# A change to a kernel

A Trainium2 kernel in Tile. Each change is traced through the code before it is run; then its result is given, and at the end why.

## The inputs

From the reference program:

~~~python
D_MODEL = 2048
BATCH = 1
SEQ = 256
DEPTH = 2
GRID_W = 64
MIX_WIDTH = D_MODEL
DIFF_HEADS = 8
DIFF_QK_DIM = MIX_WIDTH // (4 * DIFF_HEADS)
DIFF_V_DIM = 2 * DIFF_QK_DIM
DIFF_W = DIFF_HEADS * DIFF_V_DIM
NA_HEADS = 8
NA_HEAD_DIM = MIX_WIDTH // (2 * NA_HEADS)
NA_W = NA_HEADS * NA_HEAD_DIM
NA_WIN_ROWS = 8
NA_WIN_COLS = 16
IN_COLS = 3 * DIFF_W + 3 * NA_W
D_FF = 4 * D_MODEL
ROPE_THETA = 10000.0
EPS = 1e-6
Q_BLOCK = 128
kernel_name = "hybrid_diffattn_natten_encoder"
_drawn_inputs = setup_inputs
def setup_inputs(seed: int = 0) -> dict:
    key = jax.random.key(seed)
    ks = jax.random.split(key, 15)
    f32 = jnp.float32
    nrm = lambda k, shape, sc: jax.random.normal(k, shape, f32) * sc
    return {
        "x": nrm(ks[0], (BATCH, SEQ, D_MODEL), 1.0),
        "attn_norm": 1.0 + nrm(ks[1], (DEPTH, D_MODEL), 0.05),
        "w_in": nrm(ks[2], (DEPTH, D_MODEL, IN_COLS), D_MODEL ** -0.5),
        "lambda_q1": nrm(ks[3], (DEPTH, DIFF_QK_DIM), 0.1),
        "lambda_k1": nrm(ks[4], (DEPTH, DIFF_QK_DIM), 0.1),
        "lambda_q2": nrm(ks[5], (DEPTH, DIFF_QK_DIM), 0.1),
        "lambda_k2": nrm(ks[6], (DEPTH, DIFF_QK_DIM), 0.1),
        "diff_subln": 1.0 + nrm(ks[7], (DEPTH, DIFF_V_DIM), 0.05),
        "na_norm": 1.0 + nrm(ks[8], (DEPTH, NA_W), 0.05),
        "na_rpb": nrm(ks[9], (DEPTH, NA_HEADS, 2 * NA_WIN_ROWS - 1, 2 * NA_WIN_COLS - 1), 0.1),
        "w_out": nrm(ks[10], (DEPTH, MIX_WIDTH, D_MODEL), MIX_WIDTH ** -0.5),
        "mlp_norm": 1.0 + nrm(ks[11], (DEPTH, D_MODEL), 0.05),
        "w_mlp_in": nrm(ks[12], (DEPTH, D_MODEL, D_FF), D_MODEL ** -0.5),
        "w_mlp_out": nrm(ks[13], (DEPTH, D_FF, D_MODEL), D_FF ** -0.5),
        "final_norm": 1.0 + nrm(ks[14], (D_MODEL,), 0.05),
    }
def setup_inputs(seed=0):
    import zlib
    import numpy as np
    out = dict(_drawn_inputs(seed))
    spreads = {}
    factors = {}
    for name, (base, spread) in spreads.items():
        noise = np.random.default_rng([zlib.crc32(name.encode()), seed]).standard_normal(out[name].shape)
        drawn = base * np.exp(spread * noise) if base else spread * noise
        out[name] = __import__('jax').numpy.asarray(drawn.astype(out[name].dtype))
    for name, factor in factors.items():
        out[name] = (out[name] * factor).astype(out[name].dtype)
    return out
~~~

## The kernel

This version passes the check below.

~~~python
import math
from contextlib import ExitStack
import numpy as np
import concourse.bacc as bacc
import concourse.bass as bass
import concourse.tile as tile
from concourse import mybir
from concourse.bass_utils import run_bass_kernel_spmd
F32 = mybir.dt.float32
F32R = mybir.dt.float32r
AF = mybir.ActivationFunctionType
ALU = mybir.AluOpType
AX = mybir.AxisListType
PSUM = bass.MemoryType.PSUM
P = 128
D = 2048
S = 256
NT = S // P
DEPTH = 2
GRID_W = 64
HEADS = 8
QKD = 64
HD = 128
HALF = 1024
D_FF = 8192
KR = S // GRID_W
WIN_R, WIN_C = 8, 16
RPB_C = 2 * WIN_C - 1
RPB_HEAD = (2 * WIN_R - 1) * RPB_C
EPS = 1e-6
NK = D // P
NB = 512
NEG = -1.0e30
RUN = 5 * RPB_C + GRID_W
RPB_FIRST = RPB_HEAD - 1 - (10 * RPB_C + GRID_W - 1 + WIN_C - 1)
N_CHUNK = 4
F_PER_CHUNK = D_FF // P // N_CHUNK
SLABS = 48 + 16 + 64 + 64
IN_BLOCKS = [0, 2, 4, 1, 3, 5, 6, 8, 10, 7, 9, 11]
def body(ctx, tc, x, x_t, w, gains_in, gains_o, final_g, lam_in, rpb, ident_in, rope_in, mask_in, out):
    nc = tc.nc
    const = ctx.enter_context(tc.tile_pool(name="const", bufs=1))
    wp = ctx.enter_context(tc.tile_pool(name="wp", bufs=1))
    act = ctx.enter_context(tc.tile_pool(name="act", bufs=1))
    work = ctx.enter_context(tc.tile_pool(name="work", bufs=2))
    small = ctx.enter_context(tc.tile_pool(name="small", bufs=4))
    ps = ctx.enter_context(tc.tile_pool(name="ps", bufs=2, space=PSUM))
    gin = const.tile([P, 2 * DEPTH, NK], F32, name="gin")
    nc.scalar.dma_start(gin, gains_in)
    ident = const.tile([P, P], F32, name="ident")
    rope = const.tile([P, NT, 4, QKD], F32, name="rope")
    negmask = const.tile([P, GRID_W], F32, name="negmask")
    go = const.tile([P, DEPTH, HEADS + 1], F32, name="go")
    lam_sb = const.tile([P, DEPTH, 4, QKD], F32, name="lam_sb")
    xs = [const.tile([P, D], F32, name=f"x{t}") for t in range(NT)]
    def stream(dst, src):
        tc.keep_in_program_order(nc.sync.dma_start(dst, src))
    def load_constants(s):
        if s == 1:
            stream(ident, ident_in)
            stream(rope, rope_in)
        if 1 <= s <= NT:
            stream(xs[s - 1], x[(s - 1) * P:s * P, :])
        if s == 3:
            nc.scalar.dma_start(lam_sb, bass.AP(tensor=lam_in.tensor, offset=lam_in.offset,
                                                ap=[[0, P], [1, DEPTH * 4 * QKD]]))
            nc.scalar.dma_start(go, gains_o)
            nc.scalar.dma_start(negmask, mask_in)
    mhalf = const.tile([P, HEADS], F32, name="mhalf")
    nc.vector.memset(mhalf, -0.5)
    slab_no = [0]
    def next_slab():
        i = slab_no[0]
        slab_no[0] += 1
        raw = wp.tile([P, 2048], F32, name="raw", tag="raw", bufs=3)
        if i == 0:
            stream(raw[:, :1024], w[i, :, :1024])
            stream(raw[:, 1024:], w[i, :, 1024:])
        else:
            stream(raw, w[i])
        parts = []
        for h in range(2):
            hi = wp.tile([P, 1024], F32R, name="whi", tag="whi", bufs=4)
            lo = wp.tile([P, 1024], F32R, name="wlo", tag="wlo", bufs=4)
            step = NB if i == 0 else 1024
            for c in range(0, 1024, step):
                r = raw[:, h * 1024 + c:h * 1024 + c + step]
                nc.scalar.activation(hi[:, c:c + step], r, AF.Copy)
                nc.vector.tensor_sub(lo[:, c:c + step], r, hi[:, c:c + step].bitcast(F32))
            parts.append((hi, lo))
        return parts
    def split(dst_hi, dst_lo, src, scale):
        nc.scalar.activation(dst_hi, src, AF.Copy, scale=scale)
        nc.vector.scalar_tensor_tensor(dst_lo, src, scale, dst_hi.bitcast(F32),
                                       op0=ALU.mult, op1=ALU.subtract)
    def block_product(n_k, operand, before=None, split_tail=0):
        acc = [ps.tile([P, NB], F32, name="acc", tag="acc", bufs=4) for _ in range(NT)]
        parts = []
        todo = []
        def one(k, t):
            hi, lo = parts[k // 2]
            c0 = (k % 2) * NB
            a = operand(k)
            wh, wl = hi[:, c0:c0 + NB], lo[:, c0:c0 + NB]
            ah, al = a[:, 0, t * P:(t + 1) * P], a[:, 1, t * P:(t + 1) * P]
            nc.tensor.matmul(acc[t], ah, wh, start=k == 0, stop=False)
            nc.tensor.matmul(acc[t], al, wh, start=False, stop=False)
            nc.tensor.matmul(acc[t], ah, wl, start=False, stop=k == n_k - 1)
        n_s = n_k // 4
        for s in range(n_s):
            if before is not None:
                before(s)
            parts += next_slab()
            todo += range(4 * s, 4 * s + 4)
            if s < n_s - split_tail:
                for k in todo:
                    for t in range(NT):
                        one(k, t)
                todo = []
        for t in range(NT):
            for k in todo:
                one(k, t)
        return acc
    def rms_scale(ss, n, width):
        v = small.tile([P, n], F32, name="v")
        nc.gpsimd.tensor_scalar(v, ss, 1.0 / width, EPS, op0=ALU.mult, op1=ALU.add)
        r = small.tile([P, n], F32, name="r")
        nc.gpsimd.tensor_tensor(r, v, mhalf[:, :n], op=ALU.pow)
        return r
    class Norm:
        def __init__(self, gain):
            self.gain = gain
            self.h_t = [None] * NK
            self.ss = [small.tile([P, 4], F32, name="ss", bufs=6) for _ in range(NT)]
            self._r = [None] * NT
        def squares(self, n, t):
            junk = work.tile([P, NB], F32, name="junk", tag="tmp", bufs=3)
            nc.scalar.activation(junk, xs[t][:, n * NB:(n + 1) * NB], AF.Square,
                                 accum_out=self.ss[t][:, n:n + 1])
        def store(self, k, src):
            h = act.tile([P, 2, S], F32R, name="hT", tag="hT", bufs=NK)
            split(h[:, 0], h[:, 1], src, gin[:, self.gain, k:k + 1])
            self.h_t[k] = h
        def take(self, n):
            for t in range(NT):
                self.squares(n, t)
            for k in range(4 * n, 4 * n + 4):
                pt = ps.tile([P, S], F32, name="tp", tag="tp", bufs=2)
                for t in range(NT):
                    nc.tensor.transpose(pt[:, t * P:(t + 1) * P], xs[t][:, k * P:(k + 1) * P], ident)
                self.store(k, pt)
        def scale(self, t):
            if self._r[t] is None:
                tot = small.tile([P, 1], F32, name="tot")
                nc.vector.reduce_sum(tot, self.ss[t], axis=AX.X)
                self._r[t] = rms_scale(tot, 1, D)
            return self._r[t]
    def to_sbuf_rope(acc, r, which):
        dst = act.tile([P, 4, S], F32, name="qkT", tag="A", bufs=13)
        for t in range(NT):
            nat = work.tile([P, NB], F32, name="nat", tag="nat", bufs=4)
            tmp = work.tile([P, NB], F32, name="tmp", tag="tmp", bufs=3)
            a3 = acc[t].rearrange("p (g d) -> p g d", d=QKD)
            n3, t3 = nat.rearrange("p (g d) -> p g d", d=QKD), tmp.rearrange("p (g d) -> p g d", d=QKD)
            G, H2 = NB // QKD, QKD // 2
            cos, sin = rope[:, t, 2 * which, :], rope[:, t, 2 * which + 1, :]
            nc.vector.scalar_tensor_tensor(n3, a3, r[t], cos[:, None, :].to_broadcast([P, G, QKD]),
                                           op0=ALU.mult, op1=ALU.mult)
            nc.vector.scalar_tensor_tensor(t3[:, :, :H2], a3[:, :, H2:], r[t],
                                           sin[:, None, :H2].to_broadcast([P, G, H2]),
                                           op0=ALU.mult, op1=ALU.mult)
            nc.vector.scalar_tensor_tensor(t3[:, :, H2:], a3[:, :, :H2], r[t],
                                           sin[:, None, H2:].to_broadcast([P, G, H2]),
                                           op0=ALU.mult, op1=ALU.mult)
            nc.gpsimd.tensor_tensor(nat, nat, tmp, op=ALU.add)
            transpose_heads(dst, nat, t)
        return dst
    def transpose_heads(dst, nat, t):
        pt = ps.tile([P, 4, P], F32, name="tp", tag="tp", bufs=2)
        for j in range(4):
            nc.tensor.transpose(pt[:, j, :], nat[:, j * P:(j + 1) * P], ident)
        nc.scalar.activation(dst[:, :, t * P:(t + 1) * P], pt, AF.Copy)
    def to_sbuf_plain(acc, r):
        dst = act.tile([P, 4, S], F32, name="qkT", tag="A", bufs=13)
        for t in range(NT):
            nat = work.tile([P, NB], F32, name="nat", tag="nat", bufs=4)
            nc.scalar.activation(nat, acc[t], AF.Copy, scale=r[t])
            transpose_heads(dst, nat, t)
        return dst
    def to_sbuf_v(acc, r):
        v = act.tile([P, NT, NB], F32, name="v", tag="A", bufs=13)
        for t in range(NT):
            nc.scalar.activation(v[:, t, :], acc[t], AF.Copy, scale=r[t])
        return v
    def weights_times_v(pr, v, j):
        pw = ps.tile([P, NT, S], F32, name="tp", tag="tp", bufs=2)
        for t in range(NT):
            for kt in range(NT):
                nc.tensor.transpose(pw[:, kt, t * P:(t + 1) * P], pr[:, t, kt * P:(kt + 1) * P], ident)
        wt = work.tile([P, NT, S], F32, name="wT", tag="wT")
        nc.scalar.activation(wt, pw, AF.Copy)
        po = ps.tile([P, NT, HD], F32, name="tp", tag="tp", bufs=2)
        for t in range(NT):
            for kt in range(NT):
                nc.tensor.matmul(po[:, t, :], wt[:, kt, t * P:(t + 1) * P], v[:, kt, j * HD:(j + 1) * HD],
                                 start=kt == 0, stop=kt == NT - 1)
        return po
    def to_mix(po, scale, gain):
        o = work.tile([P, NT, HD], F32, name="o", tag="o", bufs=4)
        for t in range(NT):
            nc.vector.tensor_scalar(o[:, t, :], po[:, t, :], scale[:, t:t + 1], None, op0=ALU.mult)
        pt = ps.tile([P, S], F32, name="tp", tag="tp", bufs=2)
        for t in range(NT):
            nc.tensor.transpose(pt[:, t * P:(t + 1) * P], o[:, t, :], ident)
        m = act.tile([P, 2, 2, S], F32R, name="mix", tag="A", bufs=13) if mix_half[0] is None else mix_half[0]
        i = 0 if mix_half[0] is None else 1
        mix_half[0] = m if i == 0 else None
        split(m[:, i, 0], m[:, i, 1], pt, gain)
        return m[:, i]
    mix_half = [None]
    def diff_head(q, k, v, j, nlam, gsub):
        neg = small.tile([P, 2, NT], F32, name="neg")
        sm = small.tile([P, 2, NT], F32, name="sm")
        pr = []
        sc = [ps.tile([P, NT, S], F32, name="sc", tag="sc", bufs=2) for _ in range(2)]
        for t in range(NT):
            for m in range(2):
                nc.tensor.matmul(sc[m][:, t, :], q[m * QKD:(m + 1) * QKD, j, t * P:(t + 1) * P],
                                 k[m * QKD:(m + 1) * QKD, j, :], start=True, stop=True)
        for m in range(2):
            nc.vector.tensor_reduce(neg[:, m, :], sc[m], axis=AX.X, op=ALU.max, negate=True)
            p = work.tile([P, NT, S], F32, name="pr", tag="pr", bufs=4)
            for t in range(NT):
                nc.scalar.activation(p[:, t, :], sc[m][:, t, :], AF.Exp, bias=neg[:, m, t:t + 1],
                                     accum_out=sm[:, m, t:t + 1])
            pr.append(p)
        rs = small.tile([P, 2, NT], F32, name="rs")
        nc.vector.reciprocal(rs, sm)
        c = small.tile([P, NT], F32, name="c")
        nc.vector.scalar_tensor_tensor(c, sm[:, 0, :], nlam, rs[:, 1, :], op0=ALU.mult, op1=ALU.mult)
        wd = work.tile([P, NT, S], F32, name="wd", tag="wd")
        for t in range(NT):
            nc.vector.scalar_tensor_tensor(wd[:, t, :], pr[1][:, t, :], c[:, t:t + 1], pr[0][:, t, :],
                                           op0=ALU.mult, op1=ALU.add)
        po = weights_times_v(wd, v, j)
        ss = small.tile([P, NT], F32, name="sso")
        for t in range(NT):
            junk = work.tile([P, HD], F32, name="junk", tag="junk", bufs=1)
            nc.scalar.activation(junk, po[:, t, :], AF.Square, scale=rs[:, 0, t:t + 1],
                                 accum_out=ss[:, t:t + 1])
        r = rms_scale(ss, NT, HD)
        comb = small.tile([P, NT], F32, name="comb")
        nc.gpsimd.tensor_tensor(comb, r, rs[:, 0, :], op=ALU.mult)
        return to_mix(po, comb, gsub)
    def na_head(q, k, v, j, h, table, ss_na, gain):
        bias = work.tile([P, 6, GRID_W], F32, name="bias", tag="bias")
        th = table[:, h, :]
        windows = bass.AP(tensor=th.tensor, offset=th.offset + RUN - 1,
                          ap=[list(th.ap[0]), [-RPB_C, 6], [-1, GRID_W]])
        nc.gpsimd.tensor_tensor(bias, windows, negmask[:, None, :].to_broadcast([P, 6, GRID_W]), op=ALU.add)
        sc = ps.tile([P, NT, S], F32, name="sc", tag="sc", bufs=2)
        for t in range(NT):
            nc.tensor.matmul(sc[:, t, :], q[:, j, t * P:(t + 1) * P], k[:, j, :], start=True, stop=True)
        sb = work.tile([P, NT, S], F32, name="wd", tag="wd")
        for t in range(NT):
            nc.vector.scalar_tensor_tensor(sb[:, t, :], sc[:, t, :], HD ** -0.5,
                                           bias[:, 2 - 2 * t:6 - 2 * t, :].rearrange("p a b -> p (a b)"),
                                           op0=ALU.mult, op1=ALU.add)
        neg = small.tile([P, NT], F32, name="neg")
        nc.vector.tensor_reduce(neg, sb, axis=AX.X, op=ALU.max, negate=True)
        pr = work.tile([P, NT, S], F32, name="pr", tag="pr", bufs=4)
        sm = small.tile([P, NT], F32, name="sm")
        for t in range(NT):
            nc.scalar.activation(pr[:, t, :], sb[:, t, :], AF.Exp, bias=neg[:, t:t + 1],
                                 accum_out=sm[:, t:t + 1])
        rs = small.tile([P, NT], F32, name="rs")
        nc.vector.reciprocal(rs, sm)
        po = weights_times_v(pr, v, j)
        for t in range(NT):
            junk = work.tile([P, HD], F32, name="junk", tag="junk", bufs=1)
            nc.scalar.activation(junk, po[:, t, :], AF.Square, scale=rs[:, t:t + 1],
                                 accum_out=ss_na[t][:, h:h + 1])
        return to_mix(po, rs, gain)
    def residual(acc, n, scale):
        for t in range(NT):
            sl = xs[t][:, n * NB:(n + 1) * NB]
            if scale is None:
                nc.vector.tensor_add(sl, acc[t], sl)
            else:
                nc.vector.scalar_tensor_tensor(sl, acc[t], scale[t], sl, op0=ALU.mult, op1=ALU.add)
    norm = Norm(0)
    def prologue(s):
        st = act.tile([P, 4, S], F32, name="xT", tag="A", bufs=13)
        stream(st, x_t[s])
        for k in range(4):
            norm.store(4 * s + k, st[:, k, :])
    for l in range(DEPTH):
        if l == 0:
            first = [block_product(NK, norm.h_t.__getitem__, before=b) for b in (prologue, load_constants)]
            for t in range(NT):
                for n in range(4):
                    norm.squares(n, t)
        lam_init = 0.8 - 0.6 * math.exp(-0.3 * l)
        prod = small.tile([P, 2, QKD], F32, name="prod", bufs=1)
        nc.gpsimd.tensor_tensor(prod, lam_sb[:, l, 0:4:2, :], lam_sb[:, l, 1:4:2, :], op=ALU.mult)
        dots = small.tile([P, 2], F32, name="dots", bufs=1)
        nc.vector.reduce_sum(dots, prod, axis=AX.X)
        ex = small.tile([P, 2], F32, name="ex", bufs=1)
        nc.scalar.activation(ex, dots, AF.Exp)
        nlam = small.tile([P, 1], F32, name="nlam", bufs=2)
        nc.vector.scalar_tensor_tensor(nlam, ex[:, 1:2], -lam_init, ex[:, 0:1], op0=ALU.add, op1=ALU.subtract)
        gsub = small.tile([P, 1], F32, name="gsub", bufs=2)
        nc.vector.tensor_scalar(gsub, go[:, l, HEADS:HEADS + 1], 1.0 - lam_init, None, op0=ALU.mult)
        table = act.tile([P, HEADS, RUN + 1], F32, name="table", tag="table", bufs=1)
        for rr in range(P // GRID_W):
            src = bass.AP(tensor=rpb.tensor,
                          offset=rpb.offset + l * HEADS * RPB_HEAD + RPB_FIRST + rr * RPB_C,
                          ap=[[1, GRID_W], [RPB_HEAD, HEADS], [1, RUN]])
            nc.scalar.dma_start(table[rr * GRID_W:(rr + 1) * GRID_W, :, :RUN], src)
        r = [norm.scale(t) for t in range(NT)]
        h_t = norm.h_t
        mix = [None] * (2 * HEADS)
        ss_na = [small.tile([P, HEADS], F32, name="ssna", bufs=2) for _ in range(NT)]
        for i in range(0, 12, 3):
            b, diff = (i // 3) % 2, i < 6
            qk = []
            for w_ in range(2):
                acc = first[w_] if l == i == 0 else block_product(NK, h_t.__getitem__)
                qk.append(to_sbuf_rope(acc, r, w_) if diff else to_sbuf_plain(acc, r))
            q, k = qk
            v = to_sbuf_v(block_product(NK, h_t.__getitem__), r)
            for j in range(4):
                h = 4 * b + j
                if diff:
                    mix[h] = diff_head(q, k, v, j, nlam, gsub)
                else:
                    mix[HEADS + h] = na_head(q, k, v, j, h, table, ss_na, go[:, l, h:h + 1])
        for n in range(4):
            residual(block_product(HEADS, mix.__getitem__), n, None)
        r_na = []
        for t in range(NT):
            tot = small.tile([P, 1], F32, name="tot")
            nc.vector.reduce_sum(tot, ss_na[t], axis=AX.X)
            r_na.append(rms_scale(tot, 1, HALF))
        norm = Norm(2 * l + 1)
        for n in range(4):
            residual(block_product(HEADS, lambda kk: mix[HEADS + kk]), n, r_na)
            norm.take(n)
        r = [norm.scale(t) for t in range(NT)]
        r2 = []
        for t in range(NT):
            rr2 = small.tile([P, 1], F32, name="rr2")
            nc.gpsimd.tensor_tensor(rr2, r[t], r[t], op=ALU.mult)
            r2.append(rr2)
        h_t = norm.h_t
        last = l == DEPTH - 1
        if last:
            gb = [act.tile([P, HALF], F32, name="gb", tag="A", bufs=13) for _ in range(2)]
            for i, g in enumerate(gb):
                nc.scalar.dma_start(g, bass.AP(tensor=final_g.tensor, offset=final_g.offset + i * HALF,
                                               ap=[[0, P], [1, HALF]]))
            xg = []
        nxt = Norm(2 * l + 2) if not last else Norm(0)
        for c in range(N_CHUNK):
            us = []
            for f in range(F_PER_CHUNK):
                parts = next_slab()
                acc = ps.tile([P, S], F32, name="accu", tag="acc", bufs=4)
                for k in range(NK):
                    hi, lo = parts[k // 8]
                    wh, wl = hi[:, (k % 8) * P:(k % 8 + 1) * P], lo[:, (k % 8) * P:(k % 8 + 1) * P]
                    nc.tensor.matmul(acc, wh, h_t[k][:, 0], start=k == 0, stop=False)
                    nc.tensor.matmul(acc, wh, h_t[k][:, 1], start=False, stop=False)
                    nc.tensor.matmul(acc, wl, h_t[k][:, 0], start=False, stop=k == NK - 1)
                rl = work.tile([P, S], F32, name="rl", tag="o", bufs=4)
                nc.scalar.activation(rl, acc, AF.Relu)
                u2 = work.tile([P, S], F32, name="u2", tag="o", bufs=4)
                nc.vector.tensor_mul(u2, acc, rl)
                if f % 2 == 0:
                    pair = act.tile([P, 2, 2, S], F32R, name="u2T", tag="A", bufs=13)
                split(pair[:, f % 2, 0], pair[:, f % 2, 1], u2, 1.0)
                us.append(pair[:, f % 2])
            for n in range(4):
                end = last and c == N_CHUNK - 1 and n == 3
                residual(block_product(F_PER_CHUNK, us.__getitem__, split_tail=2 if end else 0), n, r2)
                if c == N_CHUNK - 1:
                    if last:
                        for t in range(NT):
                            nxt.squares(n, t)
                            y = act.tile([P, NB], F32, name="xg", tag="hT", bufs=NK)
                            nc.vector.tensor_mul(y, xs[t][:, n * NB:(n + 1) * NB],
                                                 gb[n // 2][:, n % 2 * NB:(n % 2 + 1) * NB])
                            xg.append(y)
                    else:
                        nxt.take(n)
        norm = nxt
    for t in range(NT):
        r = norm.scale(t)
        for n in (3, 0, 1, 2):
            y = xg[NT * n + t]
            if n % 2:
                nc.scalar.activation(y, y, AF.Copy, scale=r)
            else:
                nc.vector.tensor_scalar(y, y, r, None, op0=ALU.mult)
            (nc.scalar if n % 2 else nc.sync).dma_start(out[t * P:(t + 1) * P, n * NB:(n + 1) * NB], y)
def _rope_tables():
    inv = (1.0 / (np.float32(10000.0) ** (np.arange(0, QKD, 2, dtype=np.float32) / np.float32(QKD)))).astype(np.float32)
    ang = np.arange(S, dtype=np.float32)[:, None] * inv[None, :]
    c, s = np.cos(ang).astype(np.float32), np.sin(ang).astype(np.float32)
    cos, sin = np.concatenate([c, c], 1), np.concatenate([-s, s], 1)
    scale = np.float32(QKD ** -0.5)
    tab = np.stack([cos * scale, sin * scale, cos, sin], 1).astype(np.float32)
    return np.ascontiguousarray(tab.reshape(NT, P, 4, QKD).transpose(1, 0, 2, 3))
def _window_mask():
    c = np.arange(GRID_W)
    cs = np.clip(c - WIN_C // 2, 0, GRID_W - WIN_C)
    kc = np.arange(GRID_W)
    ok = (kc[None, :] >= cs[:, None]) & (kc[None, :] < cs[:, None] + WIN_C)
    m = np.where(ok, 0.0, NEG).astype(np.float32)
    return np.concatenate([m, m], 0)
def _pack_weights(w_in, w_out, w_mlp_in, w_mlp_out):
    slabs = np.empty((DEPTH, SLABS, P, 2048), np.float32)
    def moving(a):
        K, N = a.shape
        a = a.reshape(K // NB, 4, P, N // NB, NB).transpose(3, 0, 2, 1, 4)
        return a.reshape(N // NB, K // NB, P, 2048)
    for l in range(DEPTH):
        at = 0
        def put(a):
            nonlocal at
            slabs[l, at:at + len(a)] = a
            at += len(a)
        put(moving(w_in[l])[IN_BLOCKS].reshape(-1, P, 2048))
        put(moving(w_out[l][:HALF]).reshape(-1, P, 2048))
        put(moving(w_out[l][HALF:]).reshape(-1, P, 2048))
        stat = w_mlp_in[l].reshape(NK, P, D_FF // P, P).transpose(2, 1, 0, 3).reshape(-1, P, 2048)
        for c in range(N_CHUNK):
            put(stat[c * F_PER_CHUNK:(c + 1) * F_PER_CHUNK])
            rows = D_FF // N_CHUNK
            put(moving(w_mlp_out[l][c * rows:(c + 1) * rows]).reshape(-1, P, 2048))
        assert at == SLABS
    return slabs.reshape(DEPTH * SLABS, P, 2048)
def kernel(**inputs):
    a = {k: np.asarray(v) for k, v in inputs.items()}
    x = np.ascontiguousarray(a["x"].reshape(S, D))
    def columns(g):
        return g.reshape(-1, P).T
    gains_in = np.stack([columns(a[n][l]) for l in range(DEPTH) for n in ("attn_norm", "mlp_norm")], 1)
    gains_o = np.stack([np.concatenate([columns(a["na_norm"][l]), columns(a["diff_subln"][l])], 1)
                        for l in range(DEPTH)], 1)
    lam = np.stack([a[n] for n in ("lambda_q1", "lambda_k1", "lambda_q2", "lambda_k2")], 1)
    arrays = {
        "x": x,
        "x_t": np.ascontiguousarray(x.T.reshape(4, 4, P, S).transpose(0, 2, 1, 3)),
        "w": _pack_weights(a["w_in"], a["w_out"], a["w_mlp_in"], a["w_mlp_out"]),
        "gains_in": np.ascontiguousarray(gains_in),
        "gains_o": np.ascontiguousarray(gains_o),
        "final_g": np.ascontiguousarray(a["final_norm"]),
        "lam_in": np.ascontiguousarray(lam),
        "rpb": np.ascontiguousarray(a["na_rpb"][:, :, ::-1, ::-1]),
        "ident_in": np.eye(P, dtype=np.float32),
        "rope_in": _rope_tables(),
        "mask_in": _window_mask(),
    }
    nc = bacc.Bacc("TRN2", target_bir_lowering=False, num_devices=1)
    args = [nc.dram_tensor(f"in_{n}", v.shape, F32, kind="ExternalInput").ap() for n, v in arrays.items()]
    out = nc.dram_tensor("out", (S, D), F32, kind="ExternalOutput").ap()
    with tile.TileContext(nc, schedule_with_timeline_sim=True) as tc, ExitStack() as ctx:
        body(ctx, tc, *args, out)
    r = run_bass_kernel_spmd(nc, [{f"in_{n}": v for n, v in arrays.items()}], core_ids=[0])
    return r.results[0]["out"].reshape(1, S, D)
~~~

## The check

Each version is built for the chip and then run in the instruction-level simulator with its race detector on. The run must end, and the outputs must be finite and agree with the reference within bounds. A version can fail by a data race, a semaphore race, a deadlock, NaN or inf, wrong values, a read of memory that it has not written, or a refusal by the build. The simulator fills memory that was never written with NaN and refuses most reads of bytes that still belong to an earlier tile. Tile gives a tile its slot at its first write; tiles of one tag take their slots in the order in which the code first writes them, while other ready work may be reordered; a deadlock over slots is found when the kernel is built. The race detector takes semaphore waits and drains, with what follows from them, as order. Queue order serves between TensorE's matmuls and transposes, except in the row-tile case below; on another engine it does not order a compute instruction's write after an earlier compute instruction's read, whatever the distance. It also counts as data races, when nothing orders them, two engines on one PSUM bank and 32-partition quadrant, reads included; two matmuls from different row tiles of one tiling mode into one bank and quadrant; and two Pool instructions in which different Q7 cores both read or both write the same 16 partitions, the cores being counted from each operand's start partition. A wait on an engine's compute instruction covers its earlier compute instructions. Most reads of SBUF or PSUM bytes last written under another tensor's name are refused, padding included.

## Change 1, to the kernel above

~~~diff
--- before.py
+++ after.py
@@ -36,7 +36,8 @@
 N_CHUNK = 4
 F_PER_CHUNK = D_FF // P // N_CHUNK
 SLABS = 48 + 16 + 64 + 64
-IN_BLOCKS = [0, 2, 4, 1, 3, 5, 6, 8, 10, 7, 9, 11]
+DIFF_BLOCKS = [0, 2, 4, 1, 3, 5]
+NA_Q, NA_K, NA_V = 3 * HALF, 4 * HALF, 5 * HALF
 def body(ctx, tc, x, x_t, w, gains_in, gains_o, final_g, lam_in, rpb, ident_in, rope_in, mask_in, out):
     nc = tc.nc
     const = ctx.enter_context(tc.tile_pool(name="const", bufs=1))
@@ -68,6 +69,8 @@
             nc.scalar.dma_start(negmask, mask_in)
     mhalf = const.tile([P, HEADS], F32, name="mhalf")
     nc.vector.memset(mhalf, -0.5)
+    ones = const.tile([P, P], F32, name="ones")
+    nc.vector.memset(ones, 1.0)
     slab_no = [0]
     def next_slab():
         i = slab_no[0]
@@ -121,6 +124,16 @@
             for k in todo:
                 one(k, t)
         return acc
+    def stationary_product(h_t):
+        parts = next_slab()
+        acc = ps.tile([P, S], F32, name="accu", tag="acc", bufs=4)
+        for k in range(NK):
+            hi, lo = parts[k // 8]
+            wh, wl = hi[:, (k % 8) * P:(k % 8 + 1) * P], lo[:, (k % 8) * P:(k % 8 + 1) * P]
+            nc.tensor.matmul(acc, wh, h_t[k][:, 0], start=k == 0, stop=False)
+            nc.tensor.matmul(acc, wh, h_t[k][:, 1], start=False, stop=False)
+            nc.tensor.matmul(acc, wl, h_t[k][:, 0], start=False, stop=k == NK - 1)
+        return acc
     def rms_scale(ss, n, width):
         v = small.tile([P, n], F32, name="v")
         nc.gpsimd.tensor_scalar(v, ss, 1.0 / width, EPS, op0=ALU.mult, op1=ALU.add)
@@ -134,7 +147,7 @@
             self.ss = [small.tile([P, 4], F32, name="ss", bufs=6) for _ in range(NT)]
             self._r = [None] * NT
         def squares(self, n, t):
-            junk = work.tile([P, NB], F32, name="junk", tag="tmp", bufs=3)
+            junk = work.tile([P, NB], F32, name="junk", tag="tmp", bufs=2)
             nc.scalar.activation(junk, xs[t][:, n * NB:(n + 1) * NB], AF.Square,
                                  accum_out=self.ss[t][:, n:n + 1])
         def store(self, k, src):
@@ -156,10 +169,10 @@
                 self._r[t] = rms_scale(tot, 1, D)
             return self._r[t]
     def to_sbuf_rope(acc, r, which):
-        dst = act.tile([P, 4, S], F32, name="qkT", tag="A", bufs=13)
+        dst = act.tile([P, 4, S], F32, name="qkT", tag="A", bufs=12)
         for t in range(NT):
             nat = work.tile([P, NB], F32, name="nat", tag="nat", bufs=4)
-            tmp = work.tile([P, NB], F32, name="tmp", tag="tmp", bufs=3)
+            tmp = work.tile([P, NB], F32, name="tmp", tag="tmp", bufs=2)
             a3 = acc[t].rearrange("p (g d) -> p g d", d=QKD)
             n3, t3 = nat.rearrange("p (g d) -> p g d", d=QKD), tmp.rearrange("p (g d) -> p g d", d=QKD)
             G, H2 = NB // QKD, QKD // 2
@@ -180,24 +193,39 @@
         for j in range(4):
             nc.tensor.transpose(pt[:, j, :], nat[:, j * P:(j + 1) * P], ident)
         nc.scalar.activation(dst[:, :, t * P:(t + 1) * P], pt, AF.Copy)
-    def to_sbuf_plain(acc, r):
-        dst = act.tile([P, 4, S], F32, name="qkT", tag="A", bufs=13)
-        for t in range(NT):
-            nat = work.tile([P, NB], F32, name="nat", tag="nat", bufs=4)
-            nc.scalar.activation(nat, acc[t], AF.Copy, scale=r[t])
-            transpose_heads(dst, nat, t)
-        return dst
     def to_sbuf_v(acc, r):
-        v = act.tile([P, NT, NB], F32, name="v", tag="A", bufs=13)
+        v = act.tile([P, NT, NB], F32, name="v", tag="A", bufs=12)
         for t in range(NT):
             nc.scalar.activation(v[:, t, :], acc[t], AF.Copy, scale=r[t])
         return v
-    def weights_times_v(pr, v, j):
+    def to_sbuf_v_split(acc, r):
+        v = [act.tile([P, NT, NB], F32R, name="vs", tag="A", bufs=12) for _ in range(2)]
+        for t in range(NT):
+            split(v[0][:, t, :], v[1][:, t, :], acc[t], r[t])
+        return v
+    def split_plain(src, shape, tag, bufs):
+        hi, lo = (work.tile(shape, F32R, name="half", tag=tag, bufs=bufs) for _ in range(2))
+        nc.scalar.activation(hi, src, AF.Copy)
+        nc.vector.tensor_sub(lo, src, hi.bitcast(F32))
+        return hi, lo
+    def along_free(r):
+        pb = ps.tile([P, S], F32, name="tp", tag="tp", bufs=2)
+        for t in range(NT):
+            diag = work.tile([P, P], F32, name="diag", tag="o", bufs=4)
+            nc.vector.tensor_scalar(diag, ident, r[t], None, op0=ALU.mult)
+            nc.tensor.matmul(pb[:, t * P:(t + 1) * P], ones, diag, start=True, stop=True)
+        rb = work.tile([P, S], F32, name="rb", tag="rb", bufs=1)
+        nc.scalar.activation(rb, pb, AF.Copy)
+        return rb
+    def transposed_weights(pr):
         pw = ps.tile([P, NT, S], F32, name="tp", tag="tp", bufs=2)
         for t in range(NT):
             for kt in range(NT):
                 nc.tensor.transpose(pw[:, kt, t * P:(t + 1) * P], pr[:, t, kt * P:(kt + 1) * P], ident)
-        wt = work.tile([P, NT, S], F32, name="wT", tag="wT")
+        return pw
+    def weights_times_v(pr, v, j):
+        pw = transposed_weights(pr)
+        wt = work.tile([P, NT, S], F32, name="wT", tag="wT", bufs=4)
         nc.scalar.activation(wt, pw, AF.Copy)
         po = ps.tile([P, NT, HD], F32, name="tp", tag="tp", bufs=2)
         for t in range(NT):
@@ -212,10 +240,15 @@
         pt = ps.tile([P, S], F32, name="tp", tag="tp", bufs=2)
         for t in range(NT):
             nc.tensor.transpose(pt[:, t * P:(t + 1) * P], o[:, t, :], ident)
-        m = act.tile([P, 2, 2, S], F32R, name="mix", tag="A", bufs=13) if mix_half[0] is None else mix_half[0]
-        i = 0 if mix_half[0] is None else 1
-        mix_half[0] = m if i == 0 else None
-        split(m[:, i, 0], m[:, i, 1], pt, gain)
+        return split_mix(pt, gain)
+    def split_mix(src, gain):
+        m, mix_half[0] = mix_half[0], None
+        i = 1
+        if m is None:
+            m = act.tile([P, 2, 2, S], F32R, name="mix", tag="A", bufs=12)
+            mix_half[0] = m
+            i = 0
+        split(m[:, i, 0], m[:, i, 1], src, gain)
         return m[:, i]
     mix_half = [None]
     def diff_head(q, k, v, j, nlam, gsub):
@@ -252,7 +285,12 @@
         comb = small.tile([P, NT], F32, name="comb")
         nc.gpsimd.tensor_tensor(comb, r, rs[:, 0, :], op=ALU.mult)
         return to_mix(po, comb, gsub)
-    def na_head(q, k, v, j, h, table, ss_na, gain):
+    def na_head(h, h_t, v, rq, rb, table, gain, sq_sum):
+        q = split_plain(stationary_product(h_t), [P, S], "nat", 4)
+        acc = stationary_product(h_t)
+        kr = work.tile([P, S], F32, name="kr", tag="o", bufs=4)
+        nc.vector.tensor_mul(kr, acc, rb)
+        k = split_plain(kr, [P, S], "nat", 4)
         bias = work.tile([P, 6, GRID_W], F32, name="bias", tag="bias")
         th = table[:, h, :]
         windows = bass.AP(tensor=th.tensor, offset=th.offset + RUN - 1,
@@ -260,10 +298,13 @@
         nc.gpsimd.tensor_tensor(bias, windows, negmask[:, None, :].to_broadcast([P, 6, GRID_W]), op=ALU.add)
         sc = ps.tile([P, NT, S], F32, name="sc", tag="sc", bufs=2)
         for t in range(NT):
-            nc.tensor.matmul(sc[:, t, :], q[:, j, t * P:(t + 1) * P], k[:, j, :], start=True, stop=True)
+            ts = slice(t * P, (t + 1) * P)
+            nc.tensor.matmul(sc[:, t, :], q[0][:, ts], k[0], start=True, stop=False)
+            nc.tensor.matmul(sc[:, t, :], q[1][:, ts], k[0], start=False, stop=False)
+            nc.tensor.matmul(sc[:, t, :], q[0][:, ts], k[1], start=False, stop=True)
         sb = work.tile([P, NT, S], F32, name="wd", tag="wd")
         for t in range(NT):
-            nc.vector.scalar_tensor_tensor(sb[:, t, :], sc[:, t, :], HD ** -0.5,
+            nc.vector.scalar_tensor_tensor(sb[:, t, :], sc[:, t, :], rq[t],
                                            bias[:, 2 - 2 * t:6 - 2 * t, :].rearrange("p a b -> p (a b)"),
                                            op0=ALU.mult, op1=ALU.add)
         neg = small.tile([P, NT], F32, name="neg")
@@ -275,12 +316,23 @@
                                  accum_out=sm[:, t:t + 1])
         rs = small.tile([P, NT], F32, name="rs")
         nc.vector.reciprocal(rs, sm)
-        po = weights_times_v(pr, v, j)
-        for t in range(NT):
-            junk = work.tile([P, HD], F32, name="junk", tag="junk", bufs=1)
-            nc.scalar.activation(junk, po[:, t, :], AF.Square, scale=rs[:, t:t + 1],
-                                 accum_out=ss_na[t][:, h:h + 1])
-        return to_mix(po, rs, gain)
+        for t in range(NT):
+            nc.vector.tensor_scalar(pr[:, t, :], pr[:, t, :], rs[:, t:t + 1], None, op0=ALU.mult)
+        wt = split_plain(transposed_weights(pr), [P, NT, S], "wT", 4)
+        po = ps.tile([P, S], F32, name="tp", tag="tp", bufs=2)
+        j = h % 4
+        for kt in range(NT):
+            vh, vl = (part[:, kt, j * HD:(j + 1) * HD] for part in v)
+            nc.tensor.matmul(po, vh, wt[0][:, kt, :], start=kt == 0, stop=False)
+            nc.tensor.matmul(po, vl, wt[0][:, kt, :], start=False, stop=False)
+            nc.tensor.matmul(po, vh, wt[1][:, kt, :], start=False, stop=kt == NT - 1)
+        if h == 0:
+            nc.scalar.activation(sq_sum, po, AF.Square)
+        else:
+            sq = work.tile([P, S], F32, name="sq", tag="o", bufs=4)
+            nc.scalar.activation(sq, po, AF.Square)
+            nc.gpsimd.tensor_tensor(sq_sum, sq_sum, sq, op=ALU.add)
+        return split_mix(po, gain)
     def residual(acc, n, scale):
         for t in range(NT):
             sl = xs[t][:, n * NB:(n + 1) * NB]
@@ -290,7 +342,7 @@
                 nc.vector.scalar_tensor_tensor(sl, acc[t], scale[t], sl, op0=ALU.mult, op1=ALU.add)
     norm = Norm(0)
     def prologue(s):
-        st = act.tile([P, 4, S], F32, name="xT", tag="A", bufs=13)
+        st = act.tile([P, 4, S], F32, name="xT", tag="A", bufs=12)
         stream(st, x_t[s])
         for k in range(4):
             norm.store(4 * s + k, st[:, k, :])
@@ -320,27 +372,31 @@
         r = [norm.scale(t) for t in range(NT)]
         h_t = norm.h_t
         mix = [None] * (2 * HEADS)
-        ss_na = [small.tile([P, HEADS], F32, name="ssna", bufs=2) for _ in range(NT)]
-        for i in range(0, 12, 3):
-            b, diff = (i // 3) % 2, i < 6
+        for b in range(2):
             qk = []
             for w_ in range(2):
-                acc = first[w_] if l == i == 0 else block_product(NK, h_t.__getitem__)
-                qk.append(to_sbuf_rope(acc, r, w_) if diff else to_sbuf_plain(acc, r))
-            q, k = qk
+                acc = first[w_] if l == b == 0 else block_product(NK, h_t.__getitem__)
+                qk.append(to_sbuf_rope(acc, r, w_))
             v = to_sbuf_v(block_product(NK, h_t.__getitem__), r)
             for j in range(4):
-                h = 4 * b + j
-                if diff:
-                    mix[h] = diff_head(q, k, v, j, nlam, gsub)
-                else:
-                    mix[HEADS + h] = na_head(q, k, v, j, h, table, ss_na, go[:, l, h:h + 1])
+                mix[4 * b + j] = diff_head(*qk, v, j, nlam, gsub)
+        rb = along_free(r)
+        rq = [small.tile([P, 1], F32, name="rq") for _ in range(NT)]
+        for t in range(NT):
+            nc.gpsimd.tensor_scalar(rq[t], r[t], HD ** -0.5, None, op0=ALU.mult)
+        sq_sum = work.tile([P, S], F32, name="sq_sum", tag="sq_sum", bufs=1)
+        for b in range(2):
+            v = to_sbuf_v_split(block_product(NK, h_t.__getitem__), r)
+            for h in range(4 * b, 4 * b + 4):
+                mix[HEADS + h] = na_head(h, h_t, v, rq, rb, table, go[:, l, h:h + 1], sq_sum)
         for n in range(4):
             residual(block_product(HEADS, mix.__getitem__), n, None)
         r_na = []
         for t in range(NT):
+            pq = ps.tile([P, 1], F32, name="tp", tag="tp", bufs=2)
+            nc.tensor.matmul(pq, sq_sum[:, t * P:(t + 1) * P], ones[:, :1], start=True, stop=True)
             tot = small.tile([P, 1], F32, name="tot")
-            nc.vector.reduce_sum(tot, ss_na[t], axis=AX.X)
+            nc.vector.tensor_copy(tot, pq)
             r_na.append(rms_scale(tot, 1, HALF))
         norm = Norm(2 * l + 1)
         for n in range(4):
@@ -355,7 +411,7 @@
         h_t = norm.h_t
         last = l == DEPTH - 1
         if last:
-            gb = [act.tile([P, HALF], F32, name="gb", tag="A", bufs=13) for _ in range(2)]
+            gb = [act.tile([P, HALF], F32, name="gb", tag="A", bufs=12) for _ in range(2)]
             for i, g in enumerate(gb):
                 nc.scalar.dma_start(g, bass.AP(tensor=final_g.tensor, offset=final_g.offset + i * HALF,
                                                ap=[[0, P], [1, HALF]]))
@@ -364,20 +420,13 @@
         for c in range(N_CHUNK):
             us = []
             for f in range(F_PER_CHUNK):
-                parts = next_slab()
-                acc = ps.tile([P, S], F32, name="accu", tag="acc", bufs=4)
-                for k in range(NK):
-                    hi, lo = parts[k // 8]
-                    wh, wl = hi[:, (k % 8) * P:(k % 8 + 1) * P], lo[:, (k % 8) * P:(k % 8 + 1) * P]
-                    nc.tensor.matmul(acc, wh, h_t[k][:, 0], start=k == 0, stop=False)
-                    nc.tensor.matmul(acc, wh, h_t[k][:, 1], start=False, stop=False)
-                    nc.tensor.matmul(acc, wl, h_t[k][:, 0], start=False, stop=k == NK - 1)
+                acc = stationary_product(h_t)
                 rl = work.tile([P, S], F32, name="rl", tag="o", bufs=4)
                 nc.scalar.activation(rl, acc, AF.Relu)
                 u2 = work.tile([P, S], F32, name="u2", tag="o", bufs=4)
                 nc.vector.tensor_mul(u2, acc, rl)
                 if f % 2 == 0:
-                    pair = act.tile([P, 2, 2, S], F32R, name="u2T", tag="A", bufs=13)
+                    pair = act.tile([P, 2, 2, S], F32R, name="u2T", tag="A", bufs=12)
                 split(pair[:, f % 2, 0], pair[:, f % 2, 1], u2, 1.0)
                 us.append(pair[:, f % 2])
             for n in range(4):
@@ -424,16 +473,24 @@
         K, N = a.shape
         a = a.reshape(K // NB, 4, P, N // NB, NB).transpose(3, 0, 2, 1, 4)
         return a.reshape(N // NB, K // NB, P, 2048)
+    def stationary(a):
+        return a.reshape(NK, P, -1, P).transpose(2, 1, 0, 3).reshape(-1, P, 2048)
     for l in range(DEPTH):
         at = 0
         def put(a):
             nonlocal at
             slabs[l, at:at + len(a)] = a
             at += len(a)
-        put(moving(w_in[l])[IN_BLOCKS].reshape(-1, P, 2048))
+        put(moving(w_in[l][:, :NA_Q])[DIFF_BLOCKS].reshape(-1, P, 2048))
+        v, q, k = moving(w_in[l][:, NA_V:]), stationary(w_in[l][:, NA_Q:NA_K]), stationary(w_in[l][:, NA_K:NA_V])
+        for b in range(2):
+            put(v[b])
+            for h in range(4 * b, 4 * b + 4):
+                put(q[h:h + 1])
+                put(k[h:h + 1])
         put(moving(w_out[l][:HALF]).reshape(-1, P, 2048))
         put(moving(w_out[l][HALF:]).reshape(-1, P, 2048))
-        stat = w_mlp_in[l].reshape(NK, P, D_FF // P, P).transpose(2, 1, 0, 3).reshape(-1, P, 2048)
+        stat = stationary(w_mlp_in[l])
         for c in range(N_CHUNK):
             put(stat[c * F_PER_CHUNK:(c + 1) * F_PER_CHUNK])
             rows = D_FF // N_CHUNK
~~~

### Trace

1. Hunks in order.
- `IN_BLOCKS` becomes `DIFF_BLOCKS` plus three column offsets.
- `ones` [128,128] F32 is added to `const`.
- `stationary_product` is factored out (PSUM tag "acc").
- Tag "tmp" goes from 3 to 2 buffers and tag "A" from 13 to 12.
- `to_sbuf_plain` goes. `to_sbuf_v_split` (two F32R tiles in "A"), `split_plain`, `along_free` (PSUM "tp", "o", new tag "rb") and `transposed_weights` arrive. "wT" goes from 2 to 4 buffers.
- `split_mix` is cut out of `to_mix`.
- `na_head` is rewritten with transposed q and k, split operands and `sq_sum`.
- The main loop is split in two. `rq` is new in `small`, `sq_sum` is new in `work`, `ssna` goes, and `pq` is new in "tp".
- `_pack_weights` reorders the input slabs.

2. Slab order. `put(moving(w_in[l][:, :NA_Q])[DIFF_BLOCKS]...)` gives 6·4 = 24 slabs. Each b then gives `v[b]` (4) and four pairs q, k (8), so 24 more and 48 in all; `assert at == SLABS` still holds. The device takes the three diff products per b, then v by `block_product(NK, ...)` (4 slabs), then `stationary_product` for q and for k per head. First trip b=0, h=0: slabs 24..27 are v, 28 is q0, 29 is k0. Last trip h=7: 46 and 47. `stationary` on [2048,1024] gives (16,128,8,128), transposed to (8,128,16,128); slab column k·128+c is row k·128+p, which is what `hi[:, (k % 8) * P:...]` reads. The orders agree.

3. Does the mathematics survive? q is [hd, S] without the row scale, and `rq[t]` = r/sqrt(128) multiplies query rows on the partitions of `sc`. k is scaled along the free axis by `rb`: `ones`.T @ diag(r) gives r[n] in each row. Both hold. `pr` is multiplied by `rs` before the transpose, so po[hd, query] = sum over keys of v·p is normalised and already transposed for `split_mix`. `sq_sum` adds the squares over heads, and the matmul with `ones[:, :1]` sums over hd, giving [query, 1]. That equals the old `reduce_sum` of `ss_na`, divided by `HALF` as before.

4. First writers. `sq_sum` is written whole by `nc.scalar.activation(sq_sum, po, AF.Square)` at h == 0, before the Pool addition at h == 1. `ones` is memset over all 128 columns. `diag`, `rb`, `kr` and both halves of `split_plain` are written whole. `rq[t]` is written whole by Pool. No unwritten byte is read.

5. Operand rules. Pool touches `r`, `rq`, `sq_sum` and `sq`, all SBUF; the Trainium skill's PSUM page bars Pool from PSUM, and `po` goes only to ScalarE and VectorE. `tensor_sub(lo, src, hi.bitcast(F32))` and `tensor_mul(kr, acc, rb)` have at most one PSUM input each. Matmul outputs are at most 512 columns. F32R pairs with F32R and F32 with F32. All of these are legal.

6. PSUM. "acc" 4, "tp" 2 and "sc" 2 make 8 banks, as before. In `na_head`, t=0 issues three matmuls and ends before t=1 starts in the same bank; the second start clears bits only, and nothing adds to t=0 afterwards. `po` is one group: kt=0 starts, kt=1 ends. Do Square and the split collide on `po`? Square and hi are both on ScalarE; lo reads hi and so waits for it, and Tile orders same-bank pairs of two engines within a tensor. That closes the collision.

7. Slots, walked in code order. "A": after the diff heads 4 mix tiles are live. NA b=0 adds 2 v halves and 2 mix tiles (8). In b=1 the old v halves go, leaving 6 + 2 + 2 = 10. MLP: 8 pairs and 2 `gb` = 10. Twelve is enough. "nat": q hi, lo, k hi, lo = 4, freed after the score matmuls of the same head. "wT": 2 of 4 per NA head. "o": `kr` is freed by the k split and `sq` by the Pool addition. "tp": `pw` is freed by its split, then `po`. "tmp": at most 1 live per t in the rope. No release depends on a later tile that its tag's slots cannot hold beside it.

8. SBUF space: does the exchange balance? Removed: 4096 from "A", 2048 from "tmp". Added: `ones` 512, "wT" 4096, "rb" 1024, `sq_sum` 1024 = 6656. That is a net +512, so the total needs adding in bytes per partition, with tiles padded to 32 bytes.
- const: gin 256, ident 512, rope 2048, negmask 256, go 72→96, lam 2048, xs 16384, mhalf 32, ones 512 = 22144.
- wp: raw 24576, whi 16384, wlo 16384 = 57344.
- act: A 12·4096 = 49152, hT 16·2048 = 32768, table 8·220·4 = 7040; sum 88960.
- work: tmp 4096, nat 8192, wT 8192, o 4096, junk 512, pr 8192, wd 4096, bias 3072, rb 1024, sq_sum 1024 = 42496.
- Running sum: 210944.

9. small, slots of 32 bytes. v, r, tot, neg, sm, rs, c, sso, comb, rr2 and rq make 11 tags of 4 = 44. ss is 6; dots and ex 2; nlam and gsub 4. That is 56 slots = 1792, and prod is 512, so 2304. Total: 213248.

10. The limit: the Trainium skill's SBUF page gives 224 KiB active less 16 KiB of descriptor scratch, about 208 KiB = 212992. The new total is 256 bytes above it. As a test of the accounting, the old version: 21632 + 57344 + 93056 + 38400 + (54·32 + 512 = 2240) = 212672, which fits with 320 to spare and agrees with its passing. The growth is 576 (512 plus two more small slots net), more than the 320 left. The overrun rests on the 32-byte padding; with 4-byte packing the sum is near 212000 and would fit. It also rests on the limit being 208 KiB exactly.

11. Remaining place: `pq` [128,1] is copied out by VectorE before `rms_scale`, and `tot` has 4 buffers. This is in order.

12. Weighing. The arithmetic, slab order, first writes, banks and slot counts all close. The one fault found is the SBUF total, 213248 against 212992, which would be met while the pools are placed, before any simulation. The forecast is a build refusal for lack of space, with the padding and the exact limit as the uncertainty.

Verdict before the run: the build refuses it (chance of passing: 39 in 100).

### Result

The version was refused by the build.

~~~text
ValueError: Not enough space for pool "small" with 2.25 kb per partition, max_allocated=0 in MemoryType.SB. There was 1.84375 kb per partition left
  Pool allocated at kernel.py:47
  line 525, in kernel: with tile.TileContext(nc, schedule_with_timeline_sim=True) as tc, ExitStack() as ctx:
~~~

## Trying a fix

Steps 8 to 10 found the SBUF overrun. The 2.25 kb is step 9's 2304 bytes for "small"; 1.84375 kb is 1888 bytes left after step 8's pools. The shortfall is 416 bytes, not 256. `prod` holds 512 and can share the equal-sized "junk" slot in `work`.

~~~diff
--- before.py
+++ after.py
@@ -354,5 +354,5 @@
                     norm.squares(n, t)
         lam_init = 0.8 - 0.6 * math.exp(-0.3 * l)
-        prod = small.tile([P, 2, QKD], F32, name="prod", bufs=1)
+        prod = work.tile([P, 2, QKD], F32, name="prod", tag="junk", bufs=1)
         nc.gpsimd.tensor_tensor(prod, lam_sb[:, l, 0:4:2, :], lam_sb[:, l, 1:4:2, :], op=ALU.mult)
         dots = small.tile([P, 2], F32, name="dots", bufs=1)
~~~

"small" falls to 1792 bytes against 1888 left, and "junk" stays at 512, so the pools should fit with 96 to spare. `prod` is written whole and last read by `reduce_sum`; the diff heads' Squares already depend on `nlam`, hence on `prod`. In layer 1 `prod` waits only for earlier junk tiles. No slot cycle appears. The remaining risk is a fault that the refusal hid in the rewritten `na_head`. Chance of passing: 88 in 100.

The patched version passed the check.

The pass confirms that moving `prod` frees enough and that the sharing closes no slot cycle; the 96 bytes to spare follow from the printed sizes (the patched version was not run on a chip). It cures the fault for the check and keeps the whole change. It gives up an overlap: the second layer's `prod` now waits for the first layer's last "junk" Square. Tag "o" has slots large enough to be another place.

## Why change 1 failed

The rule that decides is the allocator's: a pool's tags, each at its buffer count times its largest tile padded to 32 bytes, must fit in what the pools placed before it leave. Before the change the pools were smaller by 576 bytes: a net 512 outside `small`, and a net two slots of 32 bytes inside it, four for `rq` less two for `ssna`. That margin let the build place them all.

On a chip. The build refuses this version, so no program exists and nothing reaches a chip.

The trace in hindsight. The forecast before the run was right, and steps 8 to 10 decided it: the per-pool sum and the padding gave the size that the build asked for, which settles the padding doubt.

Step 10 is false in "The new total is 256 bytes above it". The printed tiles outside `small` sum to 210944, which against 212992 would leave 2048; the build had 160 bytes less. Either something not printed takes them, or the limit is that much lower. The same 160 likely cuts "320 to spare" in the earlier kernel to 160; either is below the growth of 576. The limit of exactly 208 KiB is not confirmed.

The patched version passed, so the refusal hid no second fault that the check finds.

To carry over. When a change trades buffers between SBUF pools near the limit, add every slot in bytes with its 32-byte padding, the tiny statistics tiles included, and treat a spare of a few hundred bytes as uncertain because unprinted reservations may take part of it.
